# A change to a kernel

A Trainium2 kernel in raw Bass. Each change is traced through the code before it is run; then its result is given, and at the end why.

## The inputs

From the reference program:

~~~python
D_MODEL = 1024
BATCH = 1
SEQ = 256
DEPTH = 2
HEAD_DIM = 64
SB_HEADS = (3 * D_MODEL) // (8 * HEAD_DIM)
FOX_HEADS = (3 * D_MODEL) // (8 * HEAD_DIM)
SB_DIM = SB_HEADS * HEAD_DIM
FOX_DIM = FOX_HEADS * HEAD_DIM
POOL_WINDOWS = (2, 4, 8, 16)
POOL_DIM = D_MODEL // 4
POOL_GROUP = POOL_DIM // len(POOL_WINDOWS)
MIX_DIM = SB_DIM + FOX_DIM + POOL_DIM
SPLIT_POINTS = [SB_DIM, 2 * SB_DIM, 3 * SB_DIM,
                3 * SB_DIM + FOX_DIM, 3 * SB_DIM + 2 * FOX_DIM, 3 * SB_DIM + 3 * FOX_DIM,
                3 * SB_DIM + 3 * FOX_DIM + FOX_HEADS]
C_IN = 3 * SB_DIM + 3 * FOX_DIM + FOX_HEADS + POOL_DIM
Q_BLOCK = 128
MEM_LEN = 256
XA_HEADS = 4
XA_HEAD_DIM = D_MODEL // XA_HEADS
D_FF = ((8 * D_MODEL // 3 + 255) // 256) * 256
N_EXPERTS = 8
TOP_K = 2
MOE_BLOCK = 256
N_DENSE = (DEPTH + 1) // 2
N_MOE = DEPTH // 2
EPS = 1e-6
kernel_name = 'hymba_sb_fox_pool_moe_trunk'
_drawn_inputs = setup_inputs
def setup_inputs(seed: int = 0) -> dict:
    key = jax.random.key(seed)
    ks = jax.random.split(key, 26)
    f32 = jnp.float32
    def nrm(k, shape, fan_in):
        return jax.random.normal(k, shape, f32) * (fan_in ** -0.5)
    def gain(k, shape):
        return 1.0 + 0.05 * jax.random.normal(k, shape, f32)
    return {
        'x': jax.random.normal(ks[0], (BATCH, SEQ, D_MODEL), f32),
        'mem': jax.random.normal(ks[1], (BATCH, MEM_LEN, D_MODEL), f32),
        'mix_norm_pre': gain(ks[2], (DEPTH, D_MODEL)),
        'mix_norm_post': gain(ks[3], (DEPTH, D_MODEL)),
        'w_in': nrm(ks[4], (DEPTH, D_MODEL, C_IN), D_MODEL),
        'b_forget': 2.0 + 0.5 * jax.random.normal(ks[5], (DEPTH, FOX_HEADS), f32),
        'pool_w': nrm(ks[6], (DEPTH, len(POOL_WINDOWS), POOL_GROUP, POOL_GROUP), POOL_GROUP),
        'pool_scale': 1.0 + 0.1 * jax.random.normal(ks[7], (DEPTH, POOL_DIM), f32),
        'w_out': nrm(ks[8], (DEPTH, MIX_DIM, D_MODEL), MIX_DIM),
        'xa_norm_pre': gain(ks[9], (DEPTH, D_MODEL)),
        'xa_norm_post': gain(ks[10], (DEPTH, D_MODEL)),
        'mem_norm': gain(ks[11], (DEPTH, D_MODEL)),
        'xa_wq': nrm(ks[12], (DEPTH, D_MODEL, D_MODEL), D_MODEL),
        'xa_wkv': nrm(ks[13], (DEPTH, D_MODEL, 2 * D_MODEL), D_MODEL),
        'xa_wo': nrm(ks[14], (DEPTH, D_MODEL, D_MODEL), D_MODEL),
        'ffn_norm_pre': gain(ks[15], (DEPTH, D_MODEL)),
        'ffn_norm_post': gain(ks[16], (DEPTH, D_MODEL)),
        'dense_w_gate': nrm(ks[17], (N_DENSE, D_MODEL, D_FF), D_MODEL),
        'dense_w_up': nrm(ks[18], (N_DENSE, D_MODEL, D_FF), D_MODEL),
        'dense_w_down': nrm(ks[19], (N_DENSE, D_FF, D_MODEL), D_FF),
        'router_w': nrm(ks[20], (N_MOE, D_MODEL, N_EXPERTS), D_MODEL),
        'moe_w_gate': nrm(ks[21], (N_MOE, N_EXPERTS, D_MODEL, D_FF), D_MODEL),
        'moe_w_up': nrm(ks[22], (N_MOE, N_EXPERTS, D_MODEL, D_FF), D_MODEL),
        'moe_w_down': nrm(ks[23], (N_MOE, N_EXPERTS, D_FF, D_MODEL), D_FF),
    }
def setup_inputs(seed=0):
    import zlib
    import numpy as np
    out = dict(_drawn_inputs(seed))
    spreads = {}
    factors = {}
    for name, (base, spread) in spreads.items():
        noise = np.random.default_rng([zlib.crc32(name.encode()), seed]).standard_normal(out[name].shape)
        drawn = base * np.exp(spread * noise) if base else spread * noise
        out[name] = __import__('jax').numpy.asarray(drawn.astype(out[name].dtype))
    for name, factor in factors.items():
        out[name] = (out[name] * factor).astype(out[name].dtype)
    return out
~~~

## The kernel

This version passes the check below. Parts that the changes do not touch are left out, as marked.

~~~python
from contextlib import ExitStack, nullcontext
import numpy as np
import concourse.bass as bass
from concourse import mybir
ALU = mybir.AluOpType
ACT = mybir.ActivationFunctionType
AX_X = mybir.AxisListType.X
F32 = mybir.dt.float32
F32R = mybir.dt.float32r
I32 = mybir.dt.int32
U32 = mybir.dt.uint32
P = 128
D = 1024
SEQ = 256
DEPTH = 2
KT = D // P
TT = SEQ // P
# ... lines 18 to 24 left out
FFC = 256
# ... lines 26 to 32 left out
BANKS = 8
LOW = -1.0e30
TRI = P + SEQ
# ... lines 36 to 39 left out
PIECE = KT * FFC
# ... lines 41 to 44 left out
HALF_BLOCK = P // 2
WIDE = 2 * FFC
WIDE_STEPS = 6
GROUPS = 4
STRAIGHT = {0: 3, 5: 3}
WIDE_SLOTS = {3: P + P // 4, 4: SEQ}
# ... lines 51 to 57 stand in the diff
TURNED_BEFORE = {("out", 6): "memT", ("xv", 2): "xaT"}
ORDER = [(name, i) for name, count in STAGES if name not in TURNED_BEFORE.values() for i in range(count)]
for _before, _name in TURNED_BEFORE.items():
    _at = ORDER.index(_before)
    ORDER[_at:_at] = [(_name, i) for i in range(COUNT[_name])]
SPLIT_STAGES = ("mixT", "pool", "memT", "xaT", "ffT")
MIXED_IN_ORDER = [k for k in range(KT) if k % PAIRS < PAIRS - 1 or k >= 2 * PAIRS] + [PAIRS - 1, 2 * PAIRS - 1]
# ... lines 65 to 71 left out
def movers():
    who = [0]
    for layer in range(DEPTH):
        who += [1 if splits(layer, name) or name in NORMED else (i + 1) % 2 for name, i in ORDER]
    return who
MOVER = movers()
C_IDENT, C_EPS, C_FIRST = 0, 128, 132
C_IOTA, C_TWICE, C_FOLD, C_KEPT = 132, 388, 516, 644
C_TRI, C_NEG, C_ONES = 644, 772, 900
C_STRICT, C_MIN, C_CAUSAL = 1156, 1540, 1924
# ... lines 82 to 94 left out
def lay_out(given):
# ... lines 96 to 108 left out
    for n in range(STEPS):
        at = slice(n * FFC, (n + 1) * FFC)
# ... lines 111 to 113 left out
    for e in range(EXPERTS):
        for s in range(WIDE_STEPS):
            n = of_step(s)
            at = slice(s * WIDE, s * WIDE + n * FFC)
            for i in range(n):
                rows = slice(i * (D // n), (i + 1) * (D // n))
                for kind, name in (("gate", "moe_w_gate"), ("up", "moe_w_up")):
                    put(piece(e, kind, s, i), given[name][0, e][rows, at])
                first = s * WIDE + i * FFC
                put(piece(e, "down", s, i), given["moe_w_down"][0, e][first:first + FFC])
    gains = np.concatenate([given[name].reshape(-1, P) for name in
                            ("mix_norm_pre", "xa_norm_pre", "mem_norm", "ffn_norm_pre", "pool_scale")])
    return {"pieces": pieces, "gains": np.ascontiguousarray(gains.T),
            "forget": np.ascontiguousarray(given["w_in"][:, :, 6 * MIX:pool].reshape(DEPTH, KT, P, HEADS).transpose(2, 0, 1, 3)),
            "bias": np.ascontiguousarray(given["b_forget"].T),
            "router": np.ascontiguousarray(given["router_w"][0].reshape(KT, P, EXPERTS).transpose(1, 0, 2))}
# ... lines 130 to 149 left out
def build(nc, a, out, consts_dram):
    with ExitStack() as ctx:
        def sb(name, shape, dt=F32):
            return ctx.enter_context(nc.sbuf_tensor(name, shape, dt))
        def sem(name):
            return ctx.enter_context(nc.semaphore(name))
        banks = ctx.enter_context(nc.psum_tensor("banks", [P, BANKS, HALF], F32))
# ... lines 157 to 159 left out
        rows = sb("rows", [P, 2, 2 * KT * SEQ], F32R)
# ... lines 161 to 164 left out
        f_high, f_low = (eT[:, i, 0:KT * HEADS].rearrange("p (k h) -> p k h", k=KT) for i in range(2))
# ... lines 166 to 170 left out
        with ExitStack() as before_experts:
            xn = before_experts.enter_context(nc.sbuf_tensor("xn", [P, TT, D], F32))
            phase = before_experts.enter_context(nc.sbuf_tensor("phase", [P, 9 * D], F32))
            early = before_experts.enter_context(nc.sbuf_tensor("early", [P, C_END - C_KEPT], F32))
            poolw = before_experts.enter_context(nc.sbuf_tensor("poolw", [P, DEPTH, 2, P], F32))
            w_forget = before_experts.enter_context(nc.sbuf_tensor("w_forget", [P, DEPTH, KT, HEADS], F32))
            h_res = before_experts.enter_context(nc.sbuf_tensor("h_res", [P, TT, D], F32))
# ... lines 178 to 183 stand in the diff
        high_more = sb("high_more", [P, PIECE], F32R)
        low_more = sb("low_more", [P, PIECE], F32R)
        raw_more = sb("raw_more", [P, MORE, PIECE])
        kept = nc.dram_tensor("kept", (SEQ, D), F32, kind="Internal").ap()
        ident = cst[:, C_IDENT:C_IDENT + P]
        neg_tri = early[:, C_TRI - C_KEPT:C_TRI + P - C_KEPT]
        neg_ones = early[:, C_NEG - C_KEPT:C_NEG + P - C_KEPT]
        ones = early[:, C_ONES - C_KEPT:C_ONES + SEQ - C_KEPT]
        strict = early[:, C_STRICT - C_KEPT:C_STRICT + TRI - C_KEPT]
# ... lines 193 to 200 left out
        def both_parts(half):
            return banks[:, 4 + 2 * half:6 + 2 * half, :].rearrange("p b (h s) -> p b s h", h=2)
        def low_rows(half, columns):
            return (eT, eT_low)[half][:, 0:columns // P, P:2 * P]
# ... lines 205 to 216 left out
        (x_high, x_low), (mix_high, mix_low) = (
            [view(rows[:, i, :], j * KT * SEQ, KT, SEQ) for j in range(2)] for i in range(2))
# ... lines 219 to 228 left out
        xkT = view(phase, 0, KT, SEQ)
        xval = view(phase, 2048, TT, D)
        xqT = view(phase, 4096, KT, SEQ)
# ... lines 232 to 240 left out
        xT = view(after_heads, D, KT, SEQ)
# ... lines 242 to 262 left out
        first = view(small, 80, TT, 8)
        second = view(small, 96, TT, 8)
        chosen = view(small, 112, TT, 8)
# ... lines 266 to 271 left out
        router = view(small, 208, KT, 8)
# ... lines 273 to 316 left out
            sem(f"xa_{n}") for n in ("scored", "max", "exp", "prob", "turned", "pt", "out", "high", "mix"))
        mixed = sem("mixed")
        silu_ready = sem("silu_ready")
        gate_summed, up_summed = sem("gate_summed"), sem("up_summed")
        hidden_ready = sem("hidden_ready")
        hidden_turned = sem("hidden_turned")
# ... lines 323 to 328 stand in the diff
        logits_full = sem("logits_full")
        gap_ready, gap_exp = sem("gap_ready"), sem("gap_exp")
        chosen_ready = sem("chosen_ready")
        rank_full, rank_ready = sem("rank_full"), sem("rank_ready")
        block_full, block_taken = sem("block_full"), sem("block_taken")
        place_ready, place_g_ready = sem("place_ready"), sem("place_g_ready")
        gathered, x_ready = sem("gathered"), sem("x_ready")
# ... lines 336 to 342 left out
        def wait_moved(eng, n):
            for who, moved in enumerate((tile_act, tile_dve)):
                count = MOVER[:n].count(who)
                if count:
                    eng.wait_ge(moved, count)
        def highs_before(n):
            names = [None] + DEPTH * [name for name, _ in ORDER]
            return sum(name in SPLIT_STAGES for name in names[:n])
# ... lines 351 to 372 left out
        def split_tile(layer, stage, i):
            src = banks[:, tile(layer, stage, i) % BANKS, :]
            if stage == "pool":
                g, d = G_POOL + 2 * layer + i, 2 * PAIRS + i
                return [(mix_high[:, d, :], src[:, 0:SEQ], gcols[:, g:g + 1], mix_low[:, d, :])]
            parts = []
            for j in range(2):
                d = 2 * i + j
                g = GAIN_OF[stage] + KT * layer + d
                high, low = (mix_high, mix_low) if stage == "xaT" else (x_high, x_low)
                parts.append((high[:, d, :], src[:, j * SEQ:(j + 1) * SEQ], gcols[:, g:g + 1], low[:, d, :]))
            return parts
        def plain_tile(move, layer, stage, i):
            src = banks[:, tile(layer, stage, i) % BANKS, 0:SEQ]
            cols = slice(i // 2 * FFC, (i // 2 + 1) * FFC)
            if stage == "f":
                return move(forget[0:HEADS, 0, :], src[0:HEADS, :])
            if stage == "u":
                return move(u_pad[:, i, PAD:], src)
            if stage == "fqk":
                for h in (2 * (i % PAIRS), 2 * (i % PAIRS) + 1):
                    ins = move((fox_q if i < PAIRS else fox_k)[own_rows(h), h, :], src[own_rows(h), :],
                               HD ** -0.5 if i < PAIRS else 1.0)
                return ins
            if stage == "sqk":
                return move(qkT[:, 2 * PAIRS + i, :], src, HD ** -0.5 if i < PAIRS else 1.0)
            if stage == "xk":
                return move(xkT[:, i, :], src)
            if stage == "xq":
                return move(xqT[:, i, :], src, XHD ** -0.5)
            if stage == "ffT":
                pair = slice(2 * i, 2 * i + 2)
                return move(xT[:, pair, :].rearrange("p a b -> p (a b)"), banks[:, tile(layer, stage, i) % BANKS, :])
            dst = {"v": vals, "xv": xval, "out": res, "xo": res}[stage]
            return move(dst[:, i % 2, cols], src)
# ... lines 408 to 414 left out
        def pair_of(half, s):
            return 4 + 2 * ((half + s) % 2)
        def bank_of(half, s, b, blocks):
            return 4 + half if blocks == 1 else pair_of(half, s) + b
# ... lines 419 to 424 left out
        def count_of(eng, e):
            return eng.value_load(count_i[0:1, e:e + 1], min_val=0, max_val=SEQ)
        def experts(eng, name, do):
            for e in range(EXPERTS):
                tokens = counts[name][e]
                if e + 1 < EXPERTS:
                    counts[name].append(count_of(eng, e + 1))
# ... lines 432 to 443 left out
        def other_classes(eng, name, do):
            for e in range(EXPERTS):
                tokens, here, before = counts[name][e], STRAIGHT.get(e, 1), chosen_in[name][e]
                def choose(label, classes):
                    with nc.body(f"{name}_{label}_{e}", parent=before, valid_engines=[eng.engine]):
# ... lines 449 to 451 left out
                        rest = "_".join(str(groups) for groups in classes[1:])
# ... lines 453 to 457 left out
                for groups in range(1, GROUPS + 1):
                    if groups != here:
                        with nc.body(f"{name}_class{groups}_{e}", parent=before, valid_engines=[eng.engine]):
                            back = eng.mark_branch_hint_location()
                            back = do(e, groups) or back
# ... lines 463 to 466 left out
        def bank_wide(half, s, j):
            return 4 + j + (half * blocks_of(s) if s == WIDE_STEPS - 1 else 0)
        def taken_at(e, half, s, j):
            return TAKEN * e + 2 * WIDE // P * s + half * blocks_of(s) + j + 1
        def filled_at(e, half, s, j):
# ... lines 472 to 477 stand in the diff
            first_row = HD - HD * (h % 2) + at
            return slice(first_row, first_row + HEADS)
        def head_bank(layer, b):
            return banks[:, (tile(layer, "pool") + b) % BANKS, :]
        def cross_bank(layer, b):
# ... lines 483 to 509 left out
        counts = {}
# ... lines 511 to 513 left out
        def _(sp):
# ... lines 515 to 533 left out
            def load(c, r=0, n=None):
# ... lines 535 to 538 left out
                elif RAW <= c < more_from:
                    sp.wait_ge(low_ready, r * RAW + (c - RAW + 1))
                src = a["pieces"][bass.ds(n + c, 1), :, :].rearrange("o p n -> p (o n)") if n is not None else a["pieces"][c]
                sp.dma_start(raw_at(c), src).then_inc(raw_in[slot(c)], 16)
# ... lines 543 to 573 left out
        def _(pool):
            steps = [0]
            def chain(ins):
                steps[0] += 1
                ins.then_inc(pool_step, 1)
                pool.wait_ge(pool_step, steps[0])
# ... lines 580 to 590 left out
            for layer in range(DEPTH):
# ... lines 592 to 595 left out
                for h in range(HEADS):
                    at = decay_rows(h, 32)
                    chain(pool.tensor_scalar(fox_q[at, h, :], ones[at, :], ident[at, at.start + h:at.start + h + 1], None,
# ... lines 599 to 604 left out
                for c in range(2):
                    u = u_pad[:, c, :]
                    end = PAD + SEQ
                    def wider(dst, src, shift):
                        lo = 2 * shift - 1
                        chain(pool.tensor_tensor(dst[:, lo:end], src[:, lo:end], src[:, lo - shift:end - shift], ALU.add))
# ... lines 611 to 615 left out
                    for half, src in enumerate((run_a, run_b)):
                        rows = slice(64 * half, 64 * half + 64)
                        chain(pool.tensor_tensor(pool_r[rows, c, :], src[rows, PAD:end], inv_count[rows, c, :], ALU.mult))
# ... lines 619 to 635 left out
            def places(e):
                pool.wait_ge(gathered, KT * e)
                for t in range(TT):
                    pool.tensor_scalar(place[:, t, :], iota, rank[:, t, e:e + 1], chosen[:, t, e:e + 1],
# ... lines 640 to 646 left out
        def _(act):
            steps = [0]
            def chain(ins):
                steps[0] += 1
                ins.then_inc(act_step, 1)
                act.wait_ge(act_step, steps[0])
            def move(out_, in_, scale=1.0):
                return act.activation(out_, in_, ACT.Copy, scale=scale)
# ... lines 655 to 658 left out
            def inverse_rms(n, t, sums, bias):
                at = slice(2 * n + t, 2 * n + t + 1)
                chain(act.activation(stats[:, 1, at], sums, ACT.Ln, bias=bias, scale=1.0 / D))
                act.activation(stats[:, 2, at], stats[:, 1, at], ACT.Exp, scale=-0.5).then_inc(rms_ready, 1)
            def rms(n, t, src):
                sums = stats[:, 0, 2 * n + t:2 * n + t + 1]
                chain(act.activation(xn[:, t, :], src[:, t, :], ACT.Square, accum_out=sums))
# ... lines 666 to 668 left out
            def rms_part(n, t, block, blocks, src):
                width = D // blocks
                sums = part_sums[:, t, block:block + 1]
                act.activation(xn[:, t, block * width:(block + 1) * width], src, ACT.Square,
# ... lines 673 to 688 left out
            def take(layer, stage, i):
                n = tile(layer, stage, i)
                if splits(layer, stage):
                    act.wait_ge(tile_full, n + 1)
                    for dst, src, gain, _ in split_tile(layer, stage, i):
                        ins = move(dst, src, gain)
                    ins.then_inc(tile_high, 1)
                elif stage in NORMED:
                    act.wait_ge(tile_full, n + 1)
                    rms_part(norm(layer, 2 * NORMED.index(stage) + 1), i % 2, i // 2, 4, banks[:, n % BANKS, 0:FFC])
                elif MOVER[n] == 0:
# ... lines 700 to 717 left out
            def head_front(layer, i):
# ... lines 719 to 725 left out
                for t, cols in enumerate((slice(0, P), slice(P, TRI))):
# ... lines 727 to 745 left out
            def cross_front(layer, i):
# ... lines 747 to 750 left out
                for t in range(TT):
                    cols = slice(t * SEQ, t * SEQ + SEQ)
# ... lines 753 to 768 left out
            def take_hidden(c, r, n, first=False, last=False):
# ... lines 770 to 773 left out
                if not first:
# ... lines 775 to 810 left out
            def take_gathered(e, tokens, columns, at):
                def some(groups):
                    for d in columns:
                        act.wait_ge(gathered, KT * e + d + 1)
                        dst = rows[:, e % 2, d * 2 * SEQ:(d + 1) * 2 * SEQ]
                        dst = dst.rearrange("p (s h) -> p h s" if groups == 1 else "p (h s) -> p h s", h=2)
                        src = banks[:, at(d), :].rearrange("p (h s) -> p h s", h=2)
                        some_slots = slice(0, groups * HALF_BLOCK)
                        move(dst[:, :, some_slots], src[:, :, some_slots]).then_inc(x_ready, 1)
                with act.If(tokens < HALF_BLOCK + 1):
                    some(1)
                with act.Else():
                    some(GROUPS)
# ... lines 824 to 830 left out
            def wide_expert(e, groups):
                slots = slice(0, WIDE_SLOTS[groups])
                following = counts["act"][e + 1] if e + 1 < EXPERTS else None
# ... lines 834 to 837 left out
                def take_hidden(s):
# ... lines 839 to 841 left out
                    parts = slice(0, blocks_of(s))
                    move(eT_high[:, parts, slots], silu_wide[:, parts, slots]).then_inc(hT_half, 1)
                act.nop().then_inc(rows_out, 2 * WIDE_STEPS)
                for s in range(WIDE_STEPS):
# ... lines 846 to 853 left out
                    if following is not None and 1 <= s <= 4:
                        take_gathered(e + 1, following, (2 * s - 2, 2 * s - 1), lambda d: 6 + d % 2)
# ... lines 856 to 862 left out
            def expert(e, groups):
                if groups > 2:
                    return wide_expert(e, groups)
                blocks, stacked = (groups + 1) // 2, groups % 2
                following = counts["act"][e + 1] if e + 1 < EXPERTS else None
                def low_half(kind, half, s):
                    if stacked:
                        wait_mixed(act, piece(e, kind, s, of_step(s) - 1))
                        move(low_rows(half, width(s)),
                             in_blocks(banks[:, bank_of(half, s, blocks - 1, blocks), 0:width(s)])).then_inc(rows_out, 1)
# ... lines 873 to 880 left out
                def take_turned(s):
                    act.wait_ge(hidden_turned, step_at(e, s) + 1)
                    src = turned_of(s, blocks)
                    move(eT_high[:, 0:2 * of_step(s), 0:blocks * P], src).then_inc(hT_half, 1)
# ... lines 885 to 888 left out
                def next_rows(columns, at):
                    if following is not None:
                        take_gathered(e + 1, following, columns, at)
                if not stacked:
                    act.nop().then_inc(rows_out, 2 * WIDE_STEPS)
# ... lines 894 to 934 left out
            for layer in range(DEPTH):
                pre(layer, 0)
                if layer == 0:
                    split(0, 0)
                    act.wait_ge(vectors_in, 16)
                    act.nop().then_inc(tile_act, 1)
# ... lines 941 to 990 left out
                else:
                    for t in range(TT):
                        act.wait_ge(row_gained, t + 1)
                        move(xn_high[:, t, :], xn[:, t, :]).then_inc(row_high, 1)
                    act.wait_ge(gap_ready, 1)
                    act.activation(egap[:, :], gap[:, :], ACT.Exp).then_inc(gap_exp, 1)
# ... lines 997 to 1003 stand in the diff
                    leave = act.mark_branch_hint_location()
                    for t in range(TT):
                        act.wait_ge(sum_added, 4 * (EXPERTS - 1) + 2 * (t + 1))
                        rms(norm(layer, 5), t, res)
            for t in range(TT):
# ... lines 1009 to 1014 left out
        def _(dve):
            steps = [0]
            def chain(ins):
                steps[0] += 1
                ins.then_inc(dve_step, 1)
                dve.wait_ge(dve_step, steps[0])
# ... lines 1021 to 1023 left out
            def normed(n, t, dst, src):
                return dve.tensor_scalar(dst[:, t, :], src[:, t, :], inv_rms(n, t), None, ALU.mult)
# ... lines 1026 to 1028 left out
            def give_gain(dst, src, at, post=gpost):
                return dve.tensor_tensor(dst, src, post[:, at], ALU.mult)
            def add_to_rows(t, rows, inv, h=h_res):
                dve.scalar_tensor_tensor(out=h[:, t, :], in0=rows, scalar=inv, in1=h[:, t, :], op0=ALU.mult,
                                         op1=ALU.add).then_inc(h_ready, 1)
            def move(out_, in_, scale=1.0):
                return dve.tensor_scalar(out_, in_, scale, None, ALU.mult)
# ... lines 1036 to 1043 left out
            def take(layer, stage, i):
                n = tile(layer, stage, i)
                if splits(layer, stage):
                    dve.wait_ge(tile_high, highs_before(n) + 1)
                    for high, src, gain, dst in split_tile(layer, stage, i):
                        ins = low(dst, src, high, gain)
                    ins.then_inc(tile_dve, 1)
                elif stage in NORMED:
                    q, t, at = NORMED.index(stage), i % 2, slice(i // 2 * FFC, (i // 2 + 1) * FFC)
# ... lines 1053 to 1059 left out
                elif MOVER[n] == 1:
# ... lines 1061 to 1077 left out
            def decay(layer):
# ... lines 1079 to 1081 left out
                chain(dve.tensor_scalar(fc, fl, bias_f[0:HEADS, layer:layer + 1], 0.0, ALU.add, ALU.min))
                dve.wait_ge(forget_log, layer + 1)
                chain(dve.tensor_tensor(fl, fc, fa, ALU.subtract))
                chain(dve.tensor_tensor_scan(fc, ones[0:HEADS, :], fl, 0.0, ALU.mult, ALU.add))
# ... lines 1086 to 1090 left out
            def head_front(layer, i):
# ... lines 1092 to 1095 left out
                for t, cols in enumerate((slice(0, P), slice(P, TRI))):
                    chain(dve.tensor_tensor_reduce(out=fox_p[:, i % 2, cols], in0=head_bank(layer, i % 2)[:, cols],
                                                   in1=causal[:, cols], scale=1.0, scalar=3.0 * LOW, op0=ALU.add,
# ... lines 1099 to 1102 left out
                chain(dve.scalar_tensor_tensor(out=sb_keep[:, i % 2, :], in0=head_bank(layer, 2 + i % 3)[:, 0:TRI], scalar=0.0,
                                               in1=sb_l[:, i % 2, :], op0=ALU.max, op1=ALU.add))
                dve.tensor_tensor(sb_keep[:, i % 2, :], sb_keep[:, i % 2, :], strict, ALU.mult).then_inc(sb_kept, 1)
                dve.wait_ge(fox_exp, n + 1)
                chain(dve.reciprocal(fox_inv[:, i % 2, :], fox_sum[:, i % 2, :]))
                for t, cols in enumerate((slice(0, P), slice(P, TRI))):
# ... lines 1109 to 1129 left out
            def cross_front(layer, i):
# ... lines 1131 to 1137 left out
                for t in range(TT):
                    cols = slice(t * SEQ, t * SEQ + SEQ)
# ... lines 1140 to 1142 left out
            def xa_heads(layer):
                for i in range(2, XH + 2):
# ... lines 1145 to 1148 left out
                    both = slice(2 * j, 2 * j + 2)
                    low(mix_low[:, both, :].rearrange("p a b -> p (a b)"), cross_bank(layer, 4 + j % 2),
                        mix_high[:, both, :].rearrange("p a b -> p (a b)")).then_inc(xa_mix, 1)
            def sum_parts(half, c, r, dst, done):
                dve.wait_ge(mixed, r * RAW + (c + 1 + half - before_mixer(0)))
                dve.tensor_reduce(dst, both_parts(half), AX_X, ALU.add).then_inc(done, 1)
# ... lines 1155 to 1178 left out
            def take_output(layer, c):
                dve.wait_ge(gpost_in, 16 * (3 * layer + 3))
                before = parts_before(layer, "y")
                for t in range(TT):
# ... lines 1183 to 1186 left out
                    for hh in (1, 0):
                        at = slice(hh * HALF, (hh + 1) * HALF)
# ... lines 1189 to 1193 left out
            def find_places(e):
                for t in range(TT):
                    dve.tensor_scalar(place[:, t, :], iota, rank[:, t, e:e + 1], chosen[:, t, e:e + 1],
# ... lines 1197 to 1210 left out
            def add_share(e, i):
# ... lines 1212 to 1216 left out
                else:
                    dve.tensor_tensor(dst, banks[:, i, :], dst, ALU.add).then_inc(sum_added, 1)
            def wide_expert(e, groups):
                n = WIDE_SLOTS[groups]
                slots = slice(0, n)
                def sums(kind, half, s, dst):
                    for j in range(blocks_of(s)):
                        if j < blocks_of(s) - 1:
                            dve.wait_ge(block_full, filled_at(e, half, s, j))
                        else:
                            wait_mixed(dve, piece(e, kind, s, of_step(s) - 1))
                        at = bank_wide(half, s, j)
                        dve.tensor_reduce(dst[:, j, slots], banks[:, at, 0:2 * n].rearrange("p (h s) -> p s h", h=2), AX_X,
                                          ALU.add).then_inc(block_taken, 1)
# ... lines 1231 to 1235 left out
                def take_hidden(s):
                    dve.wait_ge(hT_half, step_at(e, s) + 1)
                    parts = slice(0, blocks_of(s))
                    if groups == 4:
                        low(eT_low[:, parts, slots], silu_wide[:, parts, slots], eT_high[:, parts, slots]).then_inc(hT_ready, 1)
                        return
                    first, rest = slice(0, P), slice(P, n)
                    low(eT_low[:, parts, first], silu_wide[:, parts, first], eT_high[:, parts, first])
# ... lines 1244 to 1265 left out
            def expert(e, groups):
                if groups > 2:
                    return wide_expert(e, groups)
                blocks, stacked = (groups + 1) // 2, groups % 2
# ... lines 1270 to 1277 left out
                def take_turned(s):
                    dve.wait_ge(hT_half, step_at(e, s) + 1)
                    src, parts = turned_of(s, blocks), slice(0, 2 * of_step(s))
                    for b in range(blocks):
                        if stacked and b == blocks - 1:
                            second = slice(b * P + HALF_BLOCK, (b + 1) * P)
                            high = eT_high[:, parts, second]
                            ins = low(high, src[:, :, second], high)
                        else:
                            cols = slice(b * P, (b + 1) * P)
                            ins = low(eT_low[:, parts, cols], src[:, :, cols], eT_high[:, parts, cols])
# ... lines 1289 to 1314 left out
                dve.nop().then_inc(block_taken, TAKEN)
# ... lines 1316 to 1322 left out
            def route_rows():
                chain(move(fold[:, :], fold_plain))
                dve.wait_ge(gpre_in, 16)
                dve.wait_ge(tile_full, after(DEPTH - 1, "ffT"))
                for t in range(TT):
                    dve.tensor_tensor(xn[:, t, :], xn[:, t, :], gpre, ALU.mult).then_inc(row_gained, 1)
# ... lines 1329 to 1334 stand in the diff
                for t in range(TT):
                    ins = dve.max(top[:, t, :], logits[:, t, :])
                chain(ins)
                for t in range(TT):
                    ins = dve.max_index(topi[:, t, :], top[:, t, :], logits[:, t, :])
                chain(ins)
                chain(dve.tensor_copy(topf, topi[:, :, :]))
                for t in range(TT):
# ... lines 1343 to 1350 stand in the diff
                chain(dve.tensor_tensor(gate2[:, :], egap[:, :], gate1[:, :], ALU.mult))
                dve.wait_ge(rank_full, 1)
                dve.tensor_copy(count_i[:, :], banks[:, 6, TT * 8:TT * 8 + 8]).then_inc(rank_ready, 1)
                chain(dve.tensor_copy(rank, view(banks[:, 6, :], 0, TT, 8)))
                find_places(0)
                counted = logits[:, 0, :]
                chain(dve.tensor_copy(counted, count_i[:, :]))
                for t in range(TT):
                    ins = dve.tensor_scalar(gate[:, t, :], first[:, t, :], gate1[:, t:t + 1], None, ALU.mult)
                chain(ins)
                for t in range(TT):
                    ins = dve.scalar_tensor_tensor(out=gate[:, t, :], in0=second[:, t, :], scalar=gate2[:, t:t + 1],
                                                   in1=gate[:, t, :], op0=ALU.mult, op1=ALU.add)
# ... lines 1364 to 1368 left out
                for t in range(TT):
                    for b, shifted in enumerate((up_to_half, past_half)):
                        ins = dve.scalar_tensor_tensor(out=rank_twice[:, b, t, :], in0=shifted, scalar=float(HALF_BLOCK),
                                                       in1=rank[:, t, :], op0=ALU.mult, op1=ALU.add)
                ins.then_inc(rank_ready, 1)
            def take_gathered(tokens, columns):
                def some(groups):
                    for d in columns:
# ... lines 1377 to 1385 stand in the diff
                    some(GROUPS)
            for layer in range(DEPTH):
                pre(layer, 0)
                if layer == 0:
                    split(0, 0)
                    dve.wait_ge(tile_act, 1)
# ... lines 1392 to 1405 left out
                if layer == 0:
                    for k in range(KT):
                        g = G_FF + KT * (DEPTH - 1) + k
# ... lines 1409 to 1436 left out
                if layer == 0:
                    split_behind(layer, "xo")
                c = first_piece(layer) + PIECES
                if layer == 0:
                    dense(0, c)
# ... lines 1442 to 1450 stand in the diff
                    dve.wait_ge(gpost_in, 16 * 3 * DEPTH)
                    gained_rows = (inner.rearrange("p a b -> p (a b)"), y_sb[:, 0, :])
                    for t in range(TT):
                        for hh in range(2):
                            add_share(EXPERTS - 1, 2 * t + hh)
                        dve.wait_ge(sum_added, 4 * (EXPERTS - 1) + 2 * (t + 1))
                        give_gain(gained_rows[t], res[:, t, :], slice(0, D), gpost_last).then_inc(gained, 1)
# ... lines 1458 to 1465 left out
        def _(pe):
# ... lines 1467 to 1485 left out
            every = slice(None)
# ... lines 1487 to 1489 left out
            def turn_stage(layer, stage, src, ready, count):
                for t in range(TT):
                    pe.wait_ge(ready, count - TT + t + 1)
                    for i in range(COUNT[stage]):
                        n = tile(layer, stage, i)
                        dst = banks[:, n % BANKS, :] if t else bank(n)
                        for j in range(2):
                            ins = pe.transpose(dst[:, j * SEQ + t * P:j * SEQ + (t + 1) * P],
                                               src[:, t, (2 * i + j) * P:(2 * i + j + 1) * P], ident)
                        if t == TT - 1:
                            ins.then_inc(tile_full, 1)
            def pieces(layer, stage, tokens=None, x=x_parts, turned=None, of=None):
                for i in range(COUNT[stage]) if of is None else of:
# ... lines 1503 to 1507 left out
                    if i % 2 == 0:
# ... lines 1509 to 1511 left out
                        wt = weights(c % SPLIT, KT, FFC)
                    dst = bank(n)[:, 0:FFC]
                    cols = slice((i % 2) * P, (i % 2 + 1) * P)
                    in_order = range(KT) if stage != "out" else MIXED_IN_ORDER
# ... lines 1516 to 1528 left out
            def head_front(layer, i):
# ... lines 1530 to 1538 left out
                for t, cols, keys in ((0, slice(0, P), P), (1, slice(P, TRI), SEQ)):
# ... lines 1540 to 1618 left out
            x_both = rows[:, 0, :].rearrange("p (h k s) -> p k h s", h=2, k=KT)
            def gate_or_up(c, at, half, turned=None, before=None):
                if before is not None:
                    pe.wait_ge((gate_summed, up_summed)[half], before)
                wait_parts(c)
                w_h, w_l = weights(at, KT, FFC)
                for j in range(FPS):
                    dst, cols = banks[:, 4 + 2 * half + j, :], slice(j * P, (j + 1) * P)
                    for k in range(KT):
# ... lines 1628 to 1631 left out
                        ins = pe.matmul(dst[:, 0:SEQ], w_l[:, k, cols], x_high[:, k, :], start=False, stop=(k == KT - 1),
                                        skip_group_check=True)
                ins.then_inc(mixed, 1)
            def down(c, at, n, begin=False, halves=False):
# ... lines 1636 to 1638 left out
                for b in range(TT):
                    for hh in range(2):
                        for j in range(FPS):
                            ins = product(banks[:, 2 * b + hh, :],
                                          parts(hT_last if halves else (hT_high, hT_low), every, j, slice(b * P, (b + 1) * P)),
                                          parts(wt, every, j, slice(hh * HALF, (hh + 1) * HALF)),
# ... lines 1645 to 1652 left out
            def gather(e, columns, at):
                pe.wait_ge(place_ready, TT * (e + 1))
                for d in columns:
                    for h, part in enumerate((xn_high, xn_low)):
                        for t in range(TT):
                            ins = pe.matmul(banks[:, at(d), h * SEQ:(h + 1) * SEQ], part[:, t, d * P:(d + 1) * P],
                                            place[:, t, :], start=(t == 0), stop=(t == TT - 1))
                    ins.then_inc(gathered, 1)
            def share(e, halves):
# ... lines 1662 to 1664 left out
                def add(blocks):
# ... lines 1666 to 1671 left out
                with pe.If(counts["pe"][e] < P + 1):
                    add(1)
                with pe.Else():
                    add(2)
            def expert(e, groups):
                blocks = (groups + 1) // 2
                each = rows[:, e % 2, :].rearrange("p (k n) -> p k n", k=KT)
                planes = rows[:, e % 2, :].rearrange("p (k h s) -> p k h s", k=KT, h=2)
                def stacked(b):
                    return groups == 2 * b + 1
# ... lines 1682 to 1685 left out
                def columns(kind, half, s):
                    per = KT // of_step(s)
                    for i in range(of_step(s)):
# ... lines 1689 to 1691 left out
                        for b in range(blocks):
                            for k in range(per):
                                ins = product(banks[:, bank_of(half, s, b, blocks), 0:width(s)], rows_of(b, i * per + k),
# ... lines 1695 to 1697 left out
                def whole(half, s):
                    done = (gate_whole, up_whole)[half]
                    if not stacked(blocks - 1):
                        return pe.nop().then_inc(done, 1)
                    pe.wait_ge(rows_out, 2 * (WIDE_STEPS * e + s) + half + 1)
                    pe.matmul(in_blocks(banks[:, bank_of(half, s, blocks - 1, blocks), 0:width(s)]), fold[:, :],
                              low_rows(half, width(s)), start=False, stop=True, skip_group_check=True).then_inc(done, 1)
# ... lines 1705 to 1712 left out
                def outputs(s, of=None, parts_of=None):
# ... lines 1714 to 1717 left out
                    for i in range(of_step(s)) if parts_of is None else parts_of:
# ... lines 1719 to 1721 left out
                        for b in of:
                            cols = slice(b * P, (b + 1) * P)
                            for hh in range(2):
                                for j in range(FPS):
                                    ins = product(banks[:, 2 * b + hh, :],
                                                  (eT_high[:, 2 * i + j, cols], eT_low[:, 2 * i + j, cols]),
                                                  parts(wt, every, j, slice(hh * HALF, (hh + 1) * HALF)),
# ... lines 1729 to 1735 left out
                            ins = pe.transpose(banks[:, at, m * SEQ + t * P:m * SEQ + (t + 1) * P],
                                               place_g[:, t, m * P:(m + 1) * P], ident)
                    ins.then_inc(spread_full, 1)
                def next_rows(pair, at):
                    if e + 1 < EXPERTS:
# ... lines 1741 to 1746 stand in the diff
                    for i in range(of_step(s)):
# ... lines 1748 to 1753 stand in the diff
                                    pe.wait_ge(block_taken, taken_at(e, 0, s, j))
                                elif s:
                                    pe.wait_ge(block_taken, taken_at(e, 1, s - 1, j + 2 * half))
                                if e + 1 < EXPERTS and s > 1 and bank_wide(half, s, j) == 6:
                                    pe.wait_ge(x_ready, KT * (e + 1) + 2 * (s - 1))
                            dst, cols = banks[:, bank_wide(half, s, j), :], slice(j * P, (j + 1) * P)
# ... lines 1760 to 1768 left out
                def wide_expert():
                    pe.nop().then_inc(gate_whole, WIDE_STEPS)
                    pe.nop().then_inc(up_whole, WIDE_STEPS)
                    pe.nop().then_inc(hidden_turned, WIDE_STEPS)
                    for s in range(WIDE_STEPS):
# ... lines 1774 to 1781 left out
                        if e + 1 < EXPERTS and 1 <= s <= 4:
                            pe.wait_ge(block_taken, taken_at(e, 1, s, blocks_of(s) - 1))
                            gather(e + 1, (2 * s - 2, 2 * s - 1), lambda d: 6 + d % 2)
                    pe.wait_ge(block_taken, taken_at(e, 0, WIDE_STEPS - 1, 0))
                    scatter(4)
# ... lines 1787 to 1793 stand in the diff
                for s in range(WIDE_STEPS):
                    if s == 3:
                        ahead = pe.mark_branch_hint_location()
                    if blocks == 1 and s:
                        pe.wait_ge(silu_ready, step_at(e, s))
                    columns("gate", 0, s)
# ... lines 1800 to 1812 left out
                    elif s:
# ... lines 1814 to 1831 left out
                    if 1 <= s <= 4 and e + 1 < EXPERTS:
                        pe.wait_ge(x_ready, KT * (e + 1) + 2 * s)
# ... lines 1834 to 1839 left out
            pe.nop().then_inc(tile_full, 1)
            keep_busy(banks[:, 0, :], AT_START)
            for layer in range(DEPTH):
                turn_stage(layer, "mixT", xn, xn_ready, TT * (3 * layer + 1))
                if layer == 0:
                    keep_busy(bank(tile(layer, "u")), BEHIND_TURN)
# ... lines 1846 to 1848 left out
                for k in range(KT):
                    ins = product(dst[0:HEADS, 0:SEQ], parts((f_high, f_low), every, k, every), parts(x_parts, every, k, every),
                                  k == 0, k == KT - 1)
# ... lines 1852 to 1879 left out
                keep_busy(bank(tile(layer, "ffT")), BEHIND_XO)
                turn_stage(layer, "ffT", xn, xn_ready, TT * (3 * layer + 3))
                c = first_piece(layer) + PIECES
                if layer == 0:
# ... lines 1884 to 1889 left out
                    pe.nop().then_inc(hidden_turned, STEPS)
                    keep_busy(banks[:, 4, :], BEHIND_DENSE)
# ... lines 1892 to 1894 left out
                wait_moved(pe, after(layer, "ffT"))
                pe.wait_ge(router_ready, 1)
                for t in range(TT):
                    for k in range(KT):
                        ins = pe.matmul(banks[:, 7, t * 8:t * 8 + 8], xT[:, k, t * P:(t + 1) * P], router[:, k, :],
                                        start=(k == 0), stop=(k == KT - 1))
# ... lines 1901 to 1918 stand in the diff
            pe.br("pe_done").branch_hint(leave)
            other_classes(pe, "pe", expert)
_INS = ["x", "mem", "mix_norm_post", "pool_w", "xa_norm_post", "ffn_norm_pre", "ffn_norm_post"]
def kernel(**inputs):
    import concourse.bacc as bacc
    from concourse.bass_utils import run_bass_kernel_spmd
# ... lines 1925 to 1938 left out
~~~

## The check

Each version is built for the chip and then run in the instruction-level simulator with its race detector on. The run must end, and the outputs must be finite and agree with the reference within bounds. A version can fail by a data race, a semaphore race, a deadlock, NaN or inf, wrong values, a read of memory that it has not written, or a refusal by the build. The simulator fills memory that was never written with NaN and refuses most reads of bytes that still belong to an earlier tile. The race detector takes semaphore waits and drains, with what follows from them, as order. Queue order serves between TensorE's matmuls and transposes, except in the row-tile case below; on another engine it does not order a compute instruction's write after an earlier compute instruction's read, whatever the distance. It also counts as data races, when nothing orders them, two engines on one PSUM bank and 32-partition quadrant, reads included; two matmuls from different row tiles of one tiling mode into one bank and quadrant; and two Pool instructions in which different Q7 cores both read or both write the same 16 partitions, the cores being counted from each operand's start partition. A wait on an engine's compute instruction covers its earlier compute instructions. Most reads of SBUF or PSUM bytes last written under another tensor's name are refused, padding included.

## Change 1, to the kernel above

~~~diff
--- before.py
+++ after.py
@@ -51,7 +51,8 @@
 MOST = {1: HALF_BLOCK, 2: P, **WIDE_SLOTS}
 TAKEN = 2 * FF // P
 FILLED = TAKEN - 2 * WIDE_STEPS
-AT_START, BEHIND_TURN, BEHIND_XO, BEHIND_DENSE, BEHIND_LOGITS = 12, 16, 26, 42, 14
+AT_START, BEHIND_TURN, BEHIND_XO, BEHIND_DENSE, BEHIND_LOGITS = 12, 16, 26, 42, 8
+FIRST_BY_ACT, FIRST_BY_DVE = (0, 1, 2, 4, 6), (3, 5, 7)
 STAGES = [("mixT", 4), ("u", 2), ("f", 1), ("fqk", 6), ("sqk", 6), ("pool", 2), ("v", 6), ("out", 8),
           ("memT", 4), ("xk", 8), ("xv", 8), ("xaT", 4), ("xq", 8), ("xo", 8), ("ffT", 4)]
 COUNT = dict(STAGES)
@@ -178,6 +179,8 @@
         xn_low = sb("xn_low", [P, TT, D], F32R)
         xn_high = sb("xn_high", [P, TT, D], F32R)
         place = sb("place", [P, TT, SEQ], F32R)
+        strict_one, every_one = place[:, 0, 0:P], place[:, 0, P:2 * P]
+        chosen_one = place[:, 1, 0:TT * 8].rearrange("p (t e) -> p t e", t=TT)
         eT_low = sb("eT_low", [P, GROUPS, SEQ], F32R)
         after_heads = sb("after_heads", [P, 4096])
         fold = sb("fold", [P, P], F32R)
@@ -323,6 +326,7 @@
         hT_half, hT_ready = sem("hT_half"), sem("hT_ready")
         gpre_in, router_ready = sem("gpre_in"), sem("router_ready")
         row_gained, row_high, row_low = sem("row_gained"), sem("row_high"), sem("row_low")
+        x_by_dve = sem("x_by_dve")
         rows_out = sem("rows_out")
         gate_whole, up_whole = sem("gate_whole"), sem("up_whole")
         y_first, y_second = sem("y_first"), sem("y_second")
@@ -472,6 +476,8 @@
             return FILLED * e + 2 * (WIDE // P - 1) * s + half * (blocks_of(s) - 1) + j + 1
         sums_up = view(after_heads, D, WIDE // P, SEQ)
         silu_wide = view(after_heads, 2048, WIDE // P, SEQ)
+        def first_bank(d):
+            return (d + KT // 2) % KT
         def own_rows(h):
             return slice(HD * (h % 2), HD * (h % 2) + HD)
         def decay_rows(h, at):
@@ -997,7 +1003,7 @@
                     split_behind(layer, "xo")
                     act.wait_ge(rank_ready, 1)
                     counts["act"] = [count_of(act, 0)]
-                    take_gathered(0, counts["act"][0], (0, 1, 2, 4, 6), lambda d: d)
+                    take_gathered(0, counts["act"][0], FIRST_BY_ACT, first_bank)
                     ahead(c_moe - 1)
                     experts(act, "act", expert)
                     act.preload_act_table_set("natural_log_exp_and_others")
@@ -1329,6 +1335,8 @@
                 for t in range(TT):
                     dve.wait_ge(row_high, t + 1)
                     low(xn_low[:, t, :], xn[:, t, :], xn_high[:, t, :]).then_inc(row_low, 1)
+                move(strict_one, strict[:, 0:P])
+                chain(move(every_one, ones[:, 0:P]))
             def route():
                 dve.wait_ge(logits_full, 1)
                 chain(dve.tensor_copy(logits.rearrange("p a b -> p (a b)"), banks[:, 7, 0:TT * 8]))
@@ -1343,8 +1351,9 @@
                     dve.tensor_scalar(first[:, t, :], iota[:, 0:8], topf[:, t, 0:1], None, ALU.is_equal)
                     ins = dve.tensor_scalar(second[:, t, :], iota[:, 0:8], topf[:, t, 1:2], None, ALU.is_equal)
                 chain(ins)
-                dve.tensor_tensor(chosen, first, second, ALU.add).then_inc(chosen_ready, 1)
+                dve.tensor_tensor(chosen_one, first, second, ALU.add).then_inc(chosen_ready, 1)
                 dve.tensor_tensor(gap[:, :], top[:, :, 1], top[:, :, 0], ALU.subtract).then_inc(gap_ready, 1)
+                chain(dve.tensor_tensor(chosen, first, second, ALU.add))
                 dve.wait_ge(gap_exp, 1)
                 chain(dve.tensor_scalar(gate2[:, :], egap[:, :], 1.0, None, ALU.add))
                 chain(dve.reciprocal(gate1[:, :], gate2[:, :]))
@@ -1377,9 +1386,9 @@
                         dve.wait_ge(gathered, d + 1)
                         dst = rows[:, 0, d * 2 * SEQ:(d + 1) * 2 * SEQ]
                         dst = dst.rearrange("p (s h) -> p h s" if groups == 1 else "p (h s) -> p h s", h=2)
-                        src = banks[:, d, :].rearrange("p (h s) -> p h s", h=2)
+                        src = banks[:, first_bank(d), :].rearrange("p (h s) -> p h s", h=2)
                         some_slots = slice(0, groups * HALF_BLOCK)
-                        move(dst[:, :, some_slots], src[:, :, some_slots]).then_inc(x_ready, 1)
+                        move(dst[:, :, some_slots], src[:, :, some_slots]).then_inc(x_by_dve, 1)
                 with dve.If(tokens < HALF_BLOCK + 1):
                     some(1)
                 with dve.Else():
@@ -1442,9 +1451,9 @@
                 else:
                     route_rows()
                     route()
+                    counts["dve"] = [count_of(dve, 0)]
+                    take_gathered(counts["dve"][0], FIRST_BY_DVE)
                     split_behind(layer, "xo")
-                    counts["dve"] = [count_of(dve, 0)]
-                    take_gathered(counts["dve"][0], (3, 5, 7))
                     ahead(c_moe - 1)
                     experts(dve, "dve", expert)
                     leave = dve.mark_branch_hint_location()
@@ -1741,6 +1750,13 @@
                         if blocks == 1 and pair[0]:
                             pe.wait_ge(x_ready, KT * (e + 1) + pair[0])
                         gather(e + 1, pair, at)
+                def wait_first_rows(i):
+                    last_k = (i + 1) * (KT // 2)
+                    by_act, by_dve = (sum(d < last_k for d in who) for who in (FIRST_BY_ACT, FIRST_BY_DVE))
+                    pe.wait_ge(x_ready, by_act)
+                    pe.wait_ge(x_by_dve, by_dve)
+                    if last_k == KT:
+                        pe.nop().then_inc(x_ready, by_dve)
                 def wide_columns(kind, half, s):
                     n = WIDE_SLOTS[groups]
                     per = KT // of_step(s)
@@ -1748,6 +1764,8 @@
                         c = piece(e, kind, s, i)
                         wait_parts(c)
                         w_h, w_l = weights_of(c, per, width(s))
+                        if e == 0 and s == 0 and half == 0:
+                            wait_first_rows(i)
                         for j in range(blocks_of(s)):
                             if i == 0:
                                 if half and of_step(s) == 2:
@@ -1787,7 +1805,11 @@
                     outputs(WIDE_STEPS - 1)
                     pe.wait_ge(spread_ready, e + 1)
                     return ahead
-                pe.wait_ge(x_ready, KT * (e + 1))
+                if e:
+                    pe.wait_ge(x_ready, KT * (e + 1))
+                elif groups <= 2:
+                    wait_first_rows(0)
+                    wait_first_rows(1)
                 if groups > 2:
                     return wide_expert()
                 pe.nop().then_inc(block_full, FILLED)
@@ -1901,18 +1923,17 @@
                 ins.then_inc(logits_full, 1)
                 keep_busy(banks[:, 5, :], BEHIND_LOGITS)
                 pe.wait_ge(chosen_ready, 1)
-                ahead, every_row = strict[:, 0:P], ones[:, 0:P]
-                for at, mask, which in ((0, ahead, slice(0, TT)), (8, every_row, slice(0, 1)),
-                                        (16, every_row, slice(0, 1)), (16, every_row, slice(1, TT))):
+                for at, mask, which in ((0, strict_one, slice(0, TT)), (8, every_one, slice(0, 1)),
+                                        (16, every_one, slice(0, 1)), (16, every_one, slice(1, TT))):
                     ins = pe.matmul(banks[:, 6, at:at + 8 * (which.stop - which.start)], mask,
-                                    chosen[:, which, :].rearrange("p t e -> p (t e)"), start=(at == 0),
+                                    chosen_one[:, which, :].rearrange("p t e -> p (t e)"), start=(at == 0),
                                     stop=(which.stop == TT and at > 0), skip_group_check=True)
                 ins.then_inc(rank_full, 1)
                 pe.wait_ge(row_high, TT)
                 pe.wait_ge(row_low, TT)
                 pe.wait_ge(rank_ready, 1)
                 counts["pe"] = [count_of(pe, 0)]
-                gather(0, range(KT), lambda d: d)
+                gather(0, range(KT), first_bank)
                 experts(pe, "pe", expert)
                 leave = pe.mark_branch_hint_location()
                 share(EXPERTS - 1, range(4))
~~~

### Trace

1. Hunks in diff order.
 - Constants: `BEHIND_LOGITS` 14 to 8; `FIRST_BY_ACT` (0,1,2,4,6), `FIRST_BY_DVE` (3,5,7).
 - `strict_one`, `every_one`, `chosen_one`: views of `place` (F32R).
 - New semaphore `x_by_dve`.
 - `first_bank(d)` = (d+4)%8.
 - ACT first `take_gathered` reads `first_bank` banks.
 - `route_rows`: two DVE copies into `place`.
 - `route`: DVE writes `chosen_one`, later `chosen`.
 - DVE `take_gathered`: banks by `first_bank`, increments `x_by_dve`.
 - DVE main: `count_of` and `take_gathered` move ahead of `split_behind`.
 - PE: `wait_first_rows`, its call in `wide_columns`, and the replaced entry wait.
 - PE rank matmuls read the `place` views; the first gather uses `first_bank`.

2. `keep_busy(banks[:, 5, :], BEHIND_LOGITS)` writes bank 5 from TensorE only. Eight instead of fourteen moves no wait. Bank 5 is next written by gather d=1 with `start=(t == 0)`. Closed.

3. View bounds. `place` is [128, 2, 256]: `strict_one` takes plane 0 columns 0..127, `every_one` plane 0 columns 128..255, `chosen_one` plane 1 columns 0..15. They are disjoint, and each is written in full by DVE before PE reads it under the tensor name `place`.

4. What lies under `place`? `xn_low` and its followers are allocated after the `before_experts` stack closes. If allocation restarts where `xn` began, `xn_low` covers `xn` (2048 words), `xn_high` covers phase 0..2047, and `place` covers phase 2048..2559, the start of `xval`. Does the earlier write now meet a late reader of `xval`? `route_rows` begins with `dve.wait_ge(tile_full, after(DEPTH - 1, "ffT"))`; the cross-attention matmuls are earlier on PE, so that wait covers them. `xn_high`, over the neighbouring part of phase, is written by ACT in the same period. Some other phase views are left out, so only the printed views are closed.

5. Are `strict` and `ones` intact when DVE copies them? On the same arithmetic, `high_more` starts at 2048+2048+512+1024+4096+128 = 9856 words and reaches 11904, while `early` starts at 11264. It therefore covers early 0..639, which holds `ones` (256..511) and the first 128 columns of `strict` (512..639). The old code read both on PE after `chosen_ready`; the new copies come before that point, so they need the bytes for less time. ACT's next stage after `split_behind` waits `rank_ready`, which follows the copies through DVE, PE and DVE again. The body of `split_behind` is left out, but a write of it there would have met the old, later read as well. No new exposure.

6. Order of the rank operands. `move(strict_one, ...)` has no increment of its own, but `chain(move(every_one, ...))` follows, and `chosen_one` increments `chosen_ready`. PE does `pe.wait_ge(chosen_ready, 1)`; a wait on a DVE instruction covers its earlier ones. `first` and `second` are complete through `chain(ins)`. Closed.

7. Legality and values of the rank matmuls. Both operands are F32R now, where both were F32. The masks are used as counting masks and the chosen entries are 0 or 1, so a reduced mantissa loses nothing; counts up to 256 accumulate in FP32. Widths are 16, 8, 8, 8 at columns 0, 8, 16, 16 of bank 6. The first has `start`, clearing the bank's bits; the second and third overwrite; the fourth adds at 16. That matches the Trainium skill's PSUM page: without `first_mm`, a matmul overwrites where the bit is clear and adds where it is set.

8. `place` is then reused by `find_places(0)`. Can DVE overwrite operands PE is still reading? `dve.wait_ge(rank_full, 1)` stands before it, and `rank_full` is raised by the last of four matmuls, which complete in order. DVE's own earlier writes are covered by that wait too. Closed by that wait.

9. `chosen` is now written after `gap`, inside `chain`, and read by `find_places(0)` as a scalar later. Pool reads it in `places(e)` after `gathered`; PE raises that after `place_ready`, so Pool follows the write. ACT needs only `gap`, whose increment still precedes. Closed.

10. First gather, banks: d=0..7 go to 4,5,6,7,0,1,2,3. Bank 6 is written at d=2, earlier than before. DVE reads it in `count_i` and again in `chain(dve.tensor_copy(rank, ...))`. `rank_ready` 1 alone would not cover the second read, but `gather` first does `pe.wait_ge(place_ready, TT * (e + 1))`, raised by `find_places(0)` after that chain. Bank 7 (logits) was copied in a chain in `route`. `wait_moved(pe, after(layer, "ffT"))` frees the rest.

11. Evacuation: ACT takes d=0,1,2,4,6 from banks 4,5,6,0,2; DVE takes d=3,5,7 from 7,1,3. The two engines never share a bank. Each waits `gathered` ≥ d+1 and PE does not return to that bank. Destinations `rows[:, 0, d*512:(d+1)*512]` are disjoint. No collision of the kind the Trainium skill's PSUM page warns about.

12. Does moving `take_gathered` before `split_behind` on DVE close a cycle? DVE waits `gathered` 4, 6, 8. PE's gather needs `place_ready`, `row_high`, `row_low`, `rank_ready`: the DVE ones are already issued, and ACT raises `row_high` and `gap_exp` before its own `split_behind`. PE writes eight different banks without waiting for any evacuation, so `gathered` reaches 8. ACT's split may wait for DVE lows through `low_ready` and raw loads, but DVE reaches them without needing ACT's split. No cycle. `count_i` is complete for `count_of`, since later chains cover its copy.

13. `wait_first_rows` by hand. i=0: `last_k` = 4, `by_act` = 3 (0,1,2), `by_dve` = 1 (3). i=1: `last_k` = 8, 5 and 3, then the nop adds 3, so `x_ready` is 8 as before. ACT raises in order 0,1,2,4,6 and DVE 3,5,7, so values 3 and 1 mean exactly d=0..3.

14. Wide first step, e=0 (`STRAIGHT` gives class 3). D_FF = 2816 = 5.5 × 512, so step 0 has two pieces and `per` is 4. Piece i=0 reads k=0..3 and writes banks 4..7, exactly those emptied by d=0..3. Piece i=1 waits for the rest before k=4..7. Meanwhile ACT and DVE read banks 0..3, untouched by `bank_wide`. The last wait precedes any output into banks 0..3 as printed, since the outputs need hidden values. The call lines 1774 to 1781 are left out; half 0 is taken as the first call.

15. Other classes of e=0: groups 1 and 2 call `wait_first_rows` 0 and 1 at entry; group 4 goes through `wide_columns`. Each path runs the nop once.

16. Semaphore race on `x_ready`? Before the nop only ACT raises it: five for e=0. ACT's increments for e=1 wait for `gathered` ≥ 9, raised by a PE matmul behind the nop. At s=2 the wait is 8+2 = 10, needing 5+3+2. `x_by_dve` has one raiser. No wait is met by an alternative set.

17. Rows slot 0 is rewritten by ACT for e=2: DVE's writes were awaited by PE through `x_by_dve`, and the later `gathered` carries that order.

18. Weighing: no fault found in the printed lines. The riskiest new access is the wide matmul starting on half the rows while banks 0..3 are still being read; `wait_first_rows(i)` before each piece closes it. The early use of `place` is closed by the `tile_full` and `rank_full` waits. Remaining doubt lies in the unseen phase views and `split_behind`. The forecast is a pass.

Verdict before the run: it passes the check (chance of passing: 83 in 100).

### Result

The version passed the check. It also gave the right result on a Trainium2 chip.

## Why change 1 passed

A near version failed with a data race:

~~~text
PsumBankConflict: PSUM bank conflict (core 0): Activation READ(banks) and the earlier PE WRITE(banks) both use PSUM bank 4, partitions 0-31, and nothing orders them: the earlier instruction is PE instruction #4481 and engine Activation is only synchronized with PE instructions through #4462.
Prior Instruction I-18341 :  PE Matmult out=[dt.float32@banks_set+2048:[[4096, 128], [1, 320]]] in=[dt.float32r@rows_set+1536:[[8192, 128], [256, 2], [1, 160]], dt.float32r@w_high_set+1536:[[6144, 128], [1, 128]]] start_tensor_calc=False stop_tensor_calc=False tile_size=(128, 128) tile_position=(0, 0) 
[cut]
~~~

From that version to this one:

~~~diff
--- before.py
+++ after.py
@@ -477,4 +477,6 @@
         sums_up = view(after_heads, D, WIDE // P, SEQ)
         silu_wide = view(after_heads, 2048, WIDE // P, SEQ)
+        def first_bank(d):
+            return (d + KT // 2) % KT
         def own_rows(h):
             return slice(HD * (h % 2), HD * (h % 2) + HD)
@@ -1002,5 +1004,5 @@
                     act.wait_ge(rank_ready, 1)
                     counts["act"] = [count_of(act, 0)]
-                    take_gathered(0, counts["act"][0], FIRST_BY_ACT, lambda d: d)
+                    take_gathered(0, counts["act"][0], FIRST_BY_ACT, first_bank)
                     ahead(c_moe - 1)
                     experts(act, "act", expert)
@@ -1385,5 +1387,5 @@
                         dst = rows[:, 0, d * 2 * SEQ:(d + 1) * 2 * SEQ]
                         dst = dst.rearrange("p (s h) -> p h s" if groups == 1 else "p (h s) -> p h s", h=2)
-                        src = banks[:, d, :].rearrange("p (h s) -> p h s", h=2)
+                        src = banks[:, first_bank(d), :].rearrange("p (h s) -> p h s", h=2)
                         some_slots = slice(0, groups * HALF_BLOCK)
                         move(dst[:, :, some_slots], src[:, :, some_slots]).then_inc(x_by_dve, 1)
@@ -1932,5 +1934,5 @@
                 pe.wait_ge(rank_ready, 1)
                 counts["pe"] = [count_of(pe, 0)]
-                gather(0, range(KT), lambda d: d)
+                gather(0, range(KT), first_bank)
                 experts(pe, "pe", expert)
                 leave = pe.mark_branch_hint_location()
~~~

The easiest place to break is the first matmuls of `wide_columns` for e=0. `wait_first_rows(0)` asks only `x_ready` 3 and `x_by_dve` 1, so d=0..3 have been copied, while d=4..7 may still be under copy. Half 0 of step 0 writes `bank_wide` 4..7 at once. `first_bank` puts d=0..3 into exactly those banks and d=4..7 into 0..3, so the early wait frees every bank that the matmuls write; `wait_first_rows(1)` covers the rest before k=4..7.

The near version kept `lambda d: d` in the gather and on ACT, and `banks[:, d, :]` on DVE, so bank 4 held d=4, which ACT copies. The message's write is at banks+2048, bank 4, from rows+1536, which is k=3 of class 3 (2 × 160 columns). The message is cut before ACT's read; the lines that differ change only the banks of the first gather and of its copies, and of those copies ACT takes only d=4 from bank 4. Banks 5 to 7 were open in the same way; the message does not name them.

The deciding rule stands in the check, the message and the Trainium skill's PSUM page: two engines may not touch one bank and quadrant unordered, reads included. The full wait `pe.wait_ge(x_ready, KT * (e + 1))` protected this before the change.

The trace in hindsight. The forecast was right. Step 14 decided it, pairing d=0..3 with banks 4..7, after step 13's counts. Step 7 is false at "the second and third overwrite": the first matmul covers columns 0..15, so the second, at columns 8..15, adds to it; only the third overwrites. Step 11 is false at "PE does not return to that bank": PE returns to banks 4..7 in step 0, guarded by `wait_first_rows`. Step 4 is inexact at "begins with": the move into `fold` and the `gpre_in` wait stand before the `tile_full` wait, but the new copies into `place` still follow it. Steps 4 and 5 rested on a guessed allocation order, and steps 5 and 12 on the left-out `split_behind`; step 14 assumed that half 0 is called first. The clean run settles these doubts for the simulator, and the chip gave the right result.

To carry over. When a full wait before matmuls is split so that they start on part of their input, check that the PSUM banks they write are those already emptied by that part, as well as that the operand rows are ready.
